# A change to a kernel

A Trainium2 kernel in raw Bass. Each change is traced through the code before it is run; then its result is given, and at the end why.

## The inputs

From the reference program:

~~~python
D_MODEL = 1024
BATCH = 1
SEQ = 512
DEPTH = 2
CTX_LEN = 256
GRID_W = 64
HEAD_DIM = 64
D_MIX = D_MODEL
GROUP_W = D_MIX // 4
Q_BLOCK = 128
ROPE_THETA = 10000.0
NORM_EPS = 1e-6
D_FF = 2816
MLA_HEADS = 4
MLA_Q_RANK = 256
MLA_KV_RANK = 128
MLA_NOPE = 64
MLA_ROPE = 32
MLA_V = 64
RWKV_HEADS = 4
RWKV_N = 64
RWKV_W_LORA = 32
RWKV_A_LORA = 32
RWKV_G_LORA = 64
RWKV_LNX_EPS = 64e-5
NA_HEADS = 4
NA_WIN_R = 8
NA_WIN_C = 16
GQA_Q_HEADS = 4
GQA_KV_HEADS = 2
MLA_COLS = MLA_Q_RANK + MLA_KV_RANK + MLA_ROPE
RWKV_COLS = 3 * GROUP_W + 2 * RWKV_W_LORA + 2 * RWKV_A_LORA + RWKV_G_LORA
NA_COLS = 3 * GROUP_W
GQA_COLS = (GQA_Q_HEADS + 2 * GQA_KV_HEADS) * HEAD_DIM
N_IN_COLS = MLA_COLS + RWKV_COLS + NA_COLS + GQA_COLS
MIX_SPLITS = [MLA_COLS, MLA_COLS + RWKV_COLS, MLA_COLS + RWKV_COLS + NA_COLS]
kernel_name = 'hybrid_parallel_group_diffusion_trunk'
~~~

The reference program's inputs, by name, type and shape:

~~~text
x: float32 [1, 512, 1024]
c: float32 [1, 1024]
ctx: float32 [1, 256, 1024]
c_ctx: float32 [1024]
w_mod: float32 [2, 1024, 9216]
b_mod: float32 [2, 9216]
norm_ffn1: float32 [2, 1024]
ffn1_w_gu: float32 [2, 1024, 5632]
ffn1_w_down: float32 [2, 2816, 1024]
norm_mix: float32 [2, 1024]
w_in: float32 [2, 1024, 2656]
w_out: float32 [2, 1024, 1024]
mla_q_norm: float32 [2, 256]
mla_kv_norm: float32 [2, 128]
mla_w_uq: float32 [2, 256, 384]
mla_w_ukv: float32 [2, 128, 512]
mla_qn: float32 [2, 96]
mla_kn: float32 [2, 96]
rwkv_shift: float32 [2, 2, 960]
rwkv_w0: float32 [2, 2, 256]
rwkv_w2: float32 [2, 2, 32, 256]
rwkv_a0: float32 [2, 2, 256]
rwkv_a2: float32 [2, 2, 32, 256]
rwkv_g2: float32 [2, 64, 256]
rwkv_k_k: float32 [2, 256]
rwkv_k_a: float32 [2, 256]
rwkv_r_k: float32 [2, 4, 64]
rwkv_lnx_g: float32 [2, 256]
rwkv_lnx_b: float32 [2, 256]
na_qn: float32 [2, 64]
na_kn: float32 [2, 64]
na_rpb: float32 [2, 4, 15, 31]
gqa_qn: float32 [2, 64]
gqa_kn: float32 [2, 64]
norm_ffn2: float32 [2, 1024]
ffn2_w_gu: float32 [2, 1024, 5632]
ffn2_w_down: float32 [2, 2816, 1024]
~~~

## The kernel

This version passes the check below. Parts that the changes do not touch are left out, as marked.

~~~python
from contextlib import ExitStack
import numpy as np
import concourse.bass as bass
from concourse import mybir
F32 = mybir.dt.float32
F32R = mybir.dt.float32r
ACT = mybir.ActivationFunctionType
ALU = mybir.AluOpType
AXX = mybir.AxisListType.X
P = 128
D_MODEL, SEQ, CTX, DEPTH, D_FF = 1024, 512, 256, 2, 2816
GRID_W, GRID_R, HEAD = 64, 8, 64
# ... lines 13 to 26 left out
G_DECAY = float(np.exp(-0.5))
MASKED = -1e30
U_QC, U_KV, U_KR, U_RW, U_WA, U_GD, U_NQ, U_NK, U_GQ, U_GK = 0, 2, 3, 4, 10, 11, 12, 14, 18, 20
# ... lines 30 to 40 left out
CONSTS = ["ident", "ones", "ones64", "center64", "rot_g", "rot_m", "ident2", "sel_sums", "spread_a", "spread_b", "spread_c"]
class Signal:
    def __init__(self, sem, first=0):
        self.sem, self.base = sem, first
    def at(self, n):
        return self.base + n
    def phase_end(self, n):
        self.base += n
def build_trunk(nc, A):
    with ExitStack() as ctx:
        start = (nc.sbuf_base + 63) // 64 * 64
        R_H = start
        R_N = R_H + KD * NT * 4
# ... lines 54 to 61 left out
        def at(name, shape, off, dt=F32):
            return nc.alloc_sbuf_tensor_at(name, shape, dt, offset=off)
# ... lines 64 to 69 left out
        TOK = NT * 4
# ... lines 71 to 73 left out
        mix = at("mix", [P, KD, NT], R_N)
# ... lines 75 to 86 left out
        K_ = {n: const[:, i, :] for i, n in enumerate(CONSTS)}
# ... lines 88 to 91 left out
        small = tmp("small", [P, 16])
# ... lines 93 to 98 left out
        gate, glu = out_sb
# ... lines 100 to 108 left out
        ps = ctx.enter_context(nc.psum_tensor("ps", [P, 8, 512], F32))
# ... lines 110 to 120 left out
        def sem(name, first=0):
# ... lines 122 to 148 left out
        EPS, LN_Q64, LN_Q96, EPS_KK, EPS_LNX, FOLD, LN_HALF, HALF_COL, HEAD_INV, HEAD_EPS, HEAD_LNC = 0, 1, 2, 3, 4, 5, 7, 8, 9, 10, 11
        STRIPES = 4
        SMALL = [1e-6, float(np.log(HEAD ** -0.5)), float(np.log(MLA_D ** -0.5)), 1e-12, 64e-5]
        def col(name, j=0, rows=slice(0, P)):
            a = COLS[name][0] + j
            return cols_all[rows, layer[0], a:a + 1]
# ... lines 155 to 278 left out
                    act.dma_start(small[:, :], A["small"]).then_inc(setup_loaded.sem, 16)
# ... lines 280 to 349 left out
        def gained_hi(act, tile, nt, mid=False):
            for span, w in tokens_of(nt):
                mm = act.activation(hn_hi[:, bass.ds(tile, 1), moved(span, mid)].rearrange("p a t -> p (a t)"),
                                    h[:, bass.ds(tile, 1), span].rearrange("p a t -> p (a t)"), ACT.Identity,
                                    scale=moda[:, w, bass.ds(tile, 1)])
# ... lines 355 to 365 left out
        def rstd_act(act, nt, half, mid=False):
            act.wait_ge(ms_ready.sem, ms_ready.at(1))
            act.activation(lnv[:, 0:nt].rearrange("p (a t) -> p a t", a=2), sum_view(nt), ACT.Ln,
                           bias=small[:, EPS:EPS + 1], scale=1.0 / D_MODEL).then_inc(ln_done.sem, 1)
            act.wait_ge(ln_done.sem, ln_done.at(1))
            for span in ([slice(0, nt)] if not mid else [LAT, CTXT]):
                mm = act.activation(rstd[:, moved(span, mid)], lnv[:, span], ACT.Exp, scale=-0.5,
                                    bias=small[:, LN_HALF:LN_HALF + 1] if half else 0.0)
# ... lines 374 to 423 left out
        def ffn(l, which, nt, following, mod_plan=None, more=True, fresh=False, nxt=None):
# ... lines 425 to 430 left out
            with nc.Block() as block:
# ... lines 432 to 460 left out
                def _(act):
# ... lines 462 to 470 left out
                    def gate_up(i, half, last):
# ... lines 472 to 477 left out
                        for span, w in tokens_of(nt):
                            mm = act.activation(gate[:, span], gate[:, span], ACT.Identity,
                                                bias=gate[:, nt + w:nt + w + 1])
# ... lines 481 to 655 left out
        def ffn_seven(l, which, following, mod_plan, fresh, nxt):
# ... lines 657 to 790 left out
            with nc.Block() as block:
# ... lines 792 to 1010 left out
                def _(dve):
# ... lines 1012 to 1015 left out
                    def gate_lo_made(n):
                        dve.wait_ge(slot_hi_ready.sem, slot_hi_ready.at(hi_at["gate", n]))
# ... lines 1018 to 1165 left out
                    def scaled(n, s):
                        dve.wait_ge(*product_at(n, ("gate", "up")[s]))
                        dve.tensor_tensor((gate, glu)[s][:, 0:NTX], plain_ps(n, s), rstd[:, 0:NTX], ALU.mult).then_inc(combined.sem, 1)
# ... lines 1169 to 1358 left out
        def in_proj(l, mj0, nt):
# ... lines 1360 to 1365 left out
            wide = [i for i in range(pairs) if i not in narrow]
# ... lines 1367 to 1372 left out
            with nc.Block() as block:
# ... lines 1374 to 1414 left out
                def _(dve):
# ... lines 1416 to 1419 left out
                    def scale(i, s):
# ... lines 1421 to 1457 left out
        def out_proj(l, nt, following, nxt, spread):
            pairs = KD // 2
            COND_BANKS = (4, 6)
            with nc.Block() as block:
# ... lines 1462 to 1471 left out
                def _(act):
                    split_hi(act, 0, KD, 0)
                    for k in range(KD):
                        act.activation(g_hi[:, k, 0:nt], mix[:, k, 0:nt], ACT.Copy).then_inc(mix_hi_ready.sem, 1)
# ... lines 1476 to 1531 left out
        bias = tmp("bias", [P, 4, 3, 256])
# ... lines 1533 to 1568 left out
        def qkv(l, nt):
# ... lines 1570 to 1572 left out
            slots = [psf[:, 1024 * i:1024 * i + NT] for i in range(3)]
# ... lines 1574 to 1580 left out
            Q = slice(0, nt)
# ... lines 1582 to 1608 left out
            with nc.Block() as block:
                @block.sync
                def _(sp):
                    sp.dma_start(rope[:, :, :], A["rope"]).then_inc(mix_loaded.sem, 16)
                    sp.dma_start(bias[:, :, :, :], A["bias"][l]).then_inc(mix_loaded.sem, 16)
# ... lines 1614 to 1616 left out
                def _(act):
                    def square(x, t):
# ... lines 1619 to 1622 left out
                        act.activation(hsq[b % N_HSQ][:, 0:t.shape[-1]], t, ACT.Square).then_inc(hsq_ready.sem, 1)
                    def q_nope(j, use, n):
# ... lines 1625 to 1630 left out
                        act.activation(q_mla[2 * j + 1][0:MLA_NOPE, Q], x[half(1), Q], ACT.Copy).then_inc(slot_freed[use % 3].sem, 1)
                    def k_nope(j, use, n):
# ... lines 1633 to 1635 left out
                        act.activation(kn_raw[j][:, :], x, ACT.Copy).then_inc(slot_freed[use % 3].sem, 1)
                    def rstds(rows, last, n):
                        t = Q if rows == QUERIES else slice(0, NT)
                        act.wait_ge(hsq_summed.sem, sums_until(last))
                        act.activation(head_ln[rows, t], sq_sums[rows, t], ACT.Ln, bias=small[rows, HEAD_EPS:HEAD_EPS + 1],
                                       scale=small[rows, HEAD_INV:HEAD_INV + 1]).then_inc(head_ln_done.sem, 1)
                        act.wait_ge(head_ln_done.sem, head_ln_done.at(n))
                        act.activation(rstd_rows[rows, t], head_ln[rows, t], ACT.Exp, scale=-0.5,
                                       bias=small[rows, HEAD_LNC:HEAD_LNC + 1]).then_inc(head_rstd_ready.sem, 1)
# ... lines 1645 to 1652 left out
                    act.activation(head_ln[:, :], slots[U_KV_SUM % 3], ACT.Ln, bias=small[:, EPS:EPS + 1],
                                   scale=1.0 / P).then_inc(slot_freed[U_KV_SUM % 3].sem, 1)
                    act.wait_ge(*freed(U_KV_SUM))
                    act.activation(kv_rstd[:, :], head_ln[:, :], ACT.Exp, scale=-0.5).then_inc(head_rstd_ready.sem, 1)
# ... lines 1657 to 1660 left out
                    act.activation(q_rope[:, Q], slots[U_QR % 3][:, Q], ACT.Copy, scale=col("mqr")).then_inc(slot_freed[U_QR % 3].sem, 1)
# ... lines 1662 to 1680 left out
                    for n, b in enumerate(TURNED_BY_ACT):
                        act.wait_ge(v_turned.sem, v_turned.at(b + 1))
                        dst, src = turned_out(b)
                        act.activation(dst, src, ACT.Copy).then_inc(slot_freed[U_TURN[b] % 3].sem, 1)
# ... lines 1685 to 1799 left out
                def _(dve):
                    def gained(x, t, g):
                        t = t[:, Q] if x in IN_QUERIES else t
                        dve.wait_ge(hsq_ready.sem, hsq_ready.at(sq_at[x] + 1))
                        dve.tensor_scalar(t, t, g, None, ALU.mult).then_inc(rope_gained.sem, 1)
# ... lines 1805 to 1823 left out
                    def values_out(use, n, t0):
                        dve.wait_ge(proj_ready.sem, proj_ready.at(n))
                        dve.tensor_copy(v_mla[:, t0:t0 + 3, :].rearrange("p a b -> p (a b)"),
                                        slots[use % 3]).then_inc(slot_freed[use % 3].sem, 1)
# ... lines 1828 to 1836 left out
                    dve.tensor_tensor(gain_pair[:, 1:2], col("mqn"), col("mkn"), ALU.mult).then_inc(gains_ready.sem, 1)
# ... lines 1838 to 1865 left out
                    dve.tensor_copy(head_rstd[:, 0:nt // P, :].rearrange("p t c -> p (t c)"),
                                    slots[U_STATS % 3][:, 0:nt // P * N_STAT]).then_inc(slot_freed[U_STATS % 3].sem, 1)
# ... lines 1868 to 1889 left out
        def attention(l, nt):
# ... lines 1891 to 1941 left out
            with nc.Block() as block:
                @block.tensor
                def _(pe):
# ... lines 1945 to 1966 left out
                    def weigh(n):
# ... lines 1968 to 1978 left out
                        pe.transpose(ps[:, 6 + n % 2, P:2 * P], sums_wide[:, n % 2, :], K_["ident"]).then_inc(pv_ready.sem, 1)
# ... lines 1980 to 2001 left out
                def _(act):
                    def exps(n, i):
# ... lines 2004 to 2006 left out
                        if scaled_by_act(n):
                            act.activation(stats[:, b:b + 1], stats[:, 12 + b:13 + b], ACT.Copy,
                                           scale=head_rstd[:, qt, stat:stat + 1]).then_inc(max_scaled.sem, 1)
# ... lines 2010 to 2014 left out
                        act.activation(probs[:, b, 0:nk], ps_s(n, i), ACT.Exp, bias=stats[:, b:b + 1],
                                       scale=head_rstd[:, qt, stat:stat + 1],
                                       accum_out=stats[:, 4 + b:5 + b]).then_inc(exp_ready[i].sem, 1)
                    def copy_first(n, i):
# ... lines 2019 to 2021 left out
                        copy_turned(n, i, 0, lambda o, x: act.activation(o, x, ACT.Copy)).then_inc(probs_t_ready[0].sem, 1)
                    def copy_sums(n):
# ... lines 2024 to 2026 left out
                        act.activation(sums_inv[:, n % 2, :], ps[:, 6 + n % 2, P:2 * P], ACT.Copy).then_inc(sums_spread.sem, 1)
                    for n in range(N + 2):
# ... lines 2029 to 2041 left out
                        if n == 0:
                            act.wait_ge(v_turned.sem, v_turned.at(1))
                            act.activation(v_na[:, 0:8, P:2 * P], late_out(8, 8), ACT.Copy).then_inc(v_na_copied.sem, 1)
# ... lines 2045 to 2047 left out
                def _(pool):
                    pool.wait_ge(keep_ready.sem, keep_ready.at(2))
                    own = 0
                    for n in range(SHIFTED):
# ... lines 2052 to 2054 left out
                        wide = lambda c: c.broadcast_to([P, width])
# ... lines 2056 to 2059 left out
                        pool.tensor_tensor(t, t, wide(keep[:, n:n + 1]), ALU.mult).then_inc(shift_step.sem, 1)
# ... lines 2061 to 2069 left out
                def _(dve):
# ... lines 2071 to 2101 left out
                    def invert_sums(n):
# ... lines 2103 to 2107 left out
                        dve.reciprocal(sums_wide[:, n % 2, :].rearrange("p (a b) -> p a b", b=HEAD),
                                       stats[:, 4 + b:6 + b].rearrange("p (a b) -> p a b", b=1).broadcast_to(
                                           [P, 2, HEAD])).then_inc(sum_inverted.sem, 1)
# ... lines 2111 to 2153 left out
        lora = tmp("lora", [P, 512])
# ... lines 2155 to 2175 left out
        y_sum = [at(f"y_sum{i}", [P, NT], R_N + (2 + i) * TOK) for i in range(2)]
# ... lines 2177 to 2185 left out
        features, features_end, rest_ready = sem("features"), sem("features_to_end"), sem("rest_ready")
# ... lines 2187 to 2190 left out
        x_ready, xt_ready, t_ready = ([sem(f"{n}{g}") for g in range(3)] for n in ("x_ready", "xt_ready", "t_ready"))
# ... lines 2192 to 2195 left out
        chunk_ready, reff_ready, yloc_added, trans_ready = (
# ... lines 2197 to 2200 left out
        fin_ps, fin_v, fin_a = sem("final_products"), sem("final_vector"), sem("final_scalar")
        def rwkv(l, nt, following):
            ROUNDS = [(hp, d) for hp in range(2) for d in range(2)]
            K_OF, R_OF, V_OF = U_RW + 2, U_RW, U_RW + 4
            slots = [psf[:, i * 1024:i * 1024 + NT] for i in range(4)]
            GROUPS, LEVELS = 3, 6
            UG = UNITS // GROUPS
            STEPS, BLOCKS = GROUPS * (LEVELS - 1), GROUPS * LEVELS
            PER_GROUP = LEVELS - 1
# ... lines 2210 to 2221 left out
            out_spans = spans if nt == NT else ((0, SEQ),)
            Q = slice(0, nt)
# ... lines 2224 to 2234 left out
            def feature_products(eng, link, r):
# ... lines 2236 to 2263 left out
                eng.tensor_tensor(bk_end[:, 0, :], bk_end[:, 0, :], f[2][:, :], ALU.mult).then_inc(features_end.sem, 1)
            def first_features(dve, link):
# ... lines 2266 to 2280 left out
                dve.tensor_tensor(kk_n[:, 0, :], kk_n[:, 0, :], y_sum[0][:, :], ALU.mult).then_inc(kk_raw.sem, 1)
# ... lines 2282 to 2292 left out
                dve.tensor_tensor(kk_n[:, 1, :], kk_n[:, 1, :], y_sum[1][:, :], ALU.mult).then_inc(kk_raw.sem, 1)
            def add_diagonal(pool, r, g):
                eye = K_["ident2"][:, 0:CH].rearrange("p (a b) -> p a b", a=1).broadcast_to([P, UG, CH])
                pool.wait_ge(wkv_masked.sem, wkv_masked.at(r * NTT + 2 * g + 2))
                pool.tensor_tensor(sc[:, of_group(g), 0, :], sc[:, of_group(g), 0, :], eye, ALU.add).then_inc(diag_ready.sem, 1)
            def place_decay(pool, r):
                i2 = K_["ident2"][:, 0:CH].rearrange("p (a b) -> p a b", a=1).broadcast_to([P, NCH, CH])
# ... lines 2300 to 2304 left out
            def first_ends(pool, link):
# ... lines 2306 to 2309 left out
                link(pool.tensor_copy(kd_sum[0][:, :], f[1][:, :]))
# ... lines 2311 to 2313 left out
                link(pool.tensor_tensor(bk_end[:, 1, :], bk_end[:, 0, :], f[1][:, :], ALU.mult))
                pool.tensor_tensor(bk_end[:, 0, :], bk_end[:, 0, :], f[2][:, :], ALU.mult).then_inc(features_end.sem, 1)
# ... lines 2316 to 2324 left out
            with nc.Block() as block:
                @block.sync
                def _(sp):
                    sp.dma_start(lora[:, :], A["lora"][l]).then_inc(lora_loaded.sem, 16)
# ... lines 2329 to 2333 left out
                def _(act):
                    own = [0]
                    def link(ins):
                        own[0] += 1
                        ins.then_inc(a_step.sem, 1)
                        act.wait_ge(a_step.sem, a_step.at(own[0]))
                    act.activation(u[0:64, U_WA, :], u[0:64, U_WA, :], ACT.Tanh).then_inc(tanh_done.sem, 1)
                    act.activation(u[0:64, U_GD, Q], u[0:64, U_GD, Q], ACT.Tanh, scale=0.5).then_inc(tanh_done.sem, 1)
                    half = small[:, HALF_COL:HALF_COL + 1]
                    def gate_tanhs(r, i):
                        hp, d = ROUNDS[r]
                        act.wait_ge(lora_ready.sem, lora_ready.at(2 * r + i + 1))
                        if r >= 1:
                            act.wait_ge(features_end.sem, features_end.at(r))
                        c = 4 * i + 2 * d + hp
                        act.activation(f[i][:, :], slots[0] if r >= 1 else slots[i], ACT.Tanh, scale=0.5,
                                       bias=half_bias[:, c:c + 1]).then_inc(gate_tanh.sem, 1)
                    def gate_decay(r):
                        act.wait_ge(gate_tanh.sem, gate_tanh.at(2 * r + 1))
                        act.activation(f[2][:, :], f[0][:, :], ACT.Identity, scale=0.5, bias=half).then_inc(gate_parts.sem, 1)
                    def gate_rate(r):
                        act.wait_ge(gate_tanh.sem, gate_tanh.at(2 * r + 2))
                        act.wait_ge(gate_parts.sem, gate_parts.at(3 * r + 1))
                        act.activation(f[0][:, :], f[1][:, :], ACT.Identity, scale=0.5, bias=half).then_inc(gate_parts.sem, 1)
                    def gate_key(r):
                        hp = ROUNDS[r][0]
                        act.wait_ge(gate_parts.sem, gate_parts.at(3 * r + 2))
                        act.activation(f[1][:, :], f[1][:, :], ACT.Identity, scale=half_ka[:, hp:hp + 1],
                                       bias=ka_mid[:, hp:hp + 1]).then_inc(gate_parts.sem, 1)
                    def key_norm(hp):
                        act.wait_ge(sums_ready.sem, sums_ready.at(hp + 1))
                        link(act.activation(y_sum[hp][:, :], slots[2 + hp], ACT.Ln, bias=small[:, EPS_KK:EPS_KK + 1]))
                        act.activation(y_sum[hp][:, :], y_sum[hp][:, :], ACT.Exp, scale=-0.5).then_inc(rsq_ready.sem, 1)
                    def spans_of(r):
                        return (f[4], f[3], f[5]) if ROUNDS[r][1] == 0 else (f[5], f[6], f[4])
                    def decay_through(r):
                        act.wait_ge(exps_in.sem, exps_in.at(r + 1))
                        act.activation(ar[:, 1 + r % 2, :], spans_of(r)[1][:, :], ACT.Exp,
                                       scale=-G_DECAY).then_inc(exps_out.sem, 1)
                    def growth(r):
                        act.activation(bk[:, 0, :], spans_of(r)[1][:, :], ACT.Exp, scale=G_DECAY).then_inc(exps_out.sem, 1)
                    def decay_before(r):
                        if r >= 1:
                            act.wait_ge(*turn_done(r - 1, 1))
                        act.activation(ar[:, 0, :], spans_of(r)[0][:, :], ACT.Exp, scale=-G_DECAY).then_inc(exps_out.sem, 1)
                    def decays_on(r):
                        if r >= 1:
                            act.wait_ge(*turn_done(r - 1, 3))
                        act.activation(bk_end[:, 0, :], spans_of(r)[2][:, :], ACT.Exp, scale=-G_DECAY).then_inc(exps_out.sem, 1)
                        act.activation(chunk_decay[:, r % 2, :], f[3][:, CH - 1::CH], ACT.Exp,
                                       scale=-G_DECAY).then_inc(exps_out.sem, 1)
                    def copy_values(hp):
                        act.wait_ge(nat_turned.sem, nat_turned.at(hp + 1))
                        act.activation(v_rw[hp][:, :, :].rearrange("p a b -> p (a b)"), slots[0], ACT.Copy).then_inc(nat_copied.sem, 1)
                    def copy_natural(r):
                        act.wait_ge(*turn_done(r, 1))
                        act.activation(a_mv[:, :, 0:64], slots[0].rearrange("p (a b) -> p a b", b=64),
                                       ACT.Copy).then_inc(nat_copied.sem, 1)
                    def transpose_out(r, li, g):
                        act.wait_ge(step_ready.sem, step_ready.at(r * STEPS + GROUPS * (li - 1) + g + 1))
                        done = xt_ready[g] if li < LEVELS - 1 else inverted
                        act.activation(xt_inv[:, of_group(g), :], in_bank(BANK_XT[g]), ACT.Copy).then_inc(done.sem, 1)
                    def w_out(r, g):
# ... lines 2397 to 2402 stand in the diff
                    act.preload_act_table_set("natural_log_exp_and_others")
                    key_norm(0)
                    decay_through(0)
                    growth(0)
                    decay_before(0)
                    copy_values(0)
                    key_norm(1)
                    copy_values(1)
                    act.wait_ge(rest_ready.sem, rest_ready.at(1))
                    decays_on(0)
                    for r, (hp, d) in enumerate(ROUNDS):
                        more = r + 1 < len(ROUNDS)
# ... lines 2415 to 2424 stand in the diff
                            gate_rate(r + 1)
                        transpose_out(r, 3, 0)
                        if more:
                            gate_key(r + 1)
# ... lines 2429 to 2441 left out
                            decay_before(r + 1)
                        w_out(r, 2)
                        if more:
                            decays_on(r + 1)
# ... lines 2446 to 2460 stand in the diff
                        hp, d = ROUNDS[r]
                        q = slice(64 * i + 32 * d, 64 * i + 32 * d + 32)
                        for a, e in spans:
                            mm = pe.matmul(out[:, a:e], lora[q, hp * P:(hp + 1) * P], u[q, U_WA, a:e],
                                           start=True, stop=True)
                        mm.then_inc(lora_ready.sem, 1)
                    def turn_tile(src):
                        for tt in range(NTT):
                            t = slice(tt * P, (tt + 1) * P)
                            mm = pe.transpose(slots[0][:, t], src[:, t], K_["ident"])
# ... lines 2471 to 2473 left out
                    def score_tile(r, tt):
                        if tt == 0:
                            pe.wait_ge(features.sem, features.at(r + 1))
                        if r >= 1 and tt == 0:
                            pe.wait_ge(reff_ready.sem, reff_ready.at(r))
# ... lines 2479 to 2486 left out
                    def first_step(r, g):
# ... lines 2488 to 2490 left out
                        for i, n in enumerate(units(g)):
                            for b in range(2):
                                pe.matmul(in_bank(BANK_X[g])[hr(b), i, :], sc[hr(b), n, 0, :], K_["ident"][hr(b), hr(b)],
                                          start=True, stop=True)
                        for b in range(2):
                            mm = pe.matmul(ps[hr(1 - b), BANK_XT[g], 0:UG * CH], K_["ident"][hr(b), hr(b)],
                                           sc[hr(b), of_group(g), 0, :], start=True, stop=True)
                        mm.then_inc(lx_ready.sem, 1)
                    def block_product(r, k, g):
                        pe.wait_ge(diag_ready.sem, diag_ready.at(GROUPS * r + g + 1))
                        pe.wait_ge(x_ready[g].sem, k + x_ready[g].at(r * PER_GROUP + 1))
# ... lines 2502 to 2506 left out
                    def step_products(r, k, g, last=False):
                        pe.wait_ge(*(mv_copied.sem, mv_copied.at(GROUPS * r + g + 1)) if last else
                                   (x_ready[g].sem, x_ready[g].at(r * PER_GROUP + 1)))
                        pe.wait_ge(t_ready[g].sem, k + t_ready[g].at(r * PER_GROUP + 1))
                        if not last:
                            pe.wait_ge(xt_ready[g].sem, k + xt_ready[g].at(r * PER_GROUP + 1))
# ... lines 2513 to 2520 left out
                    def values_product(r, g):
                        pe.wait_ge(xt_ready[g].sem, xt_ready[g].at((r + 1) * PER_GROUP))
                        for i, n in enumerate(units(g)):
                            for b in range(2):
# ... lines 2525 to 2530 stand in the diff
                        low_rank(0, i, slots[i])
                    for hp in range(2):
                        pe.wait_ge(kk_squared.sem, kk_squared.at(hp + 1))
                        for a, e in spans:
                            mm = pe.matmul(slots[2 + hp][:, a:e], K_["ones64"], y_sum[hp][:, a:e], start=True, stop=True)
                        mm.then_inc(sums_ready.sem, 1)
                    pe.wait_ge(gate_tanh.sem, gate_tanh.at(2))
                    turn_tile(u[:, V_OF, :])
                    pe.wait_ge(*values_done(0))
                    turn_tile(u[:, V_OF + 1, :])
# ... lines 2541 to 2545 left out
                    for r, (hp, d) in enumerate(ROUNDS):
                        more = r + 1 < len(ROUNDS)
                        first_step(r, 2)
                        block_product(r, 0, 0)
                        block_product(r, 0, 1)
                        if r >= 1:
                            pe.wait_ge(round_done.sem, round_done.at(r))
                        else:
# ... lines 2554 to 2565 stand in the diff
                                block_product(r, k, g)
                            for g in range(GROUPS):
# ... lines 2568 to 2573 stand in the diff
                            values_product(r, g)
                        for g in range(GROUPS):
                            step_products(r, LEVELS - 2, g, True)
                        pe.wait_ge(*nat_done(r))
                        pe.wait_ge(features_end.sem, features_end.at(r + 1))
# ... lines 2579 to 2619 left out
                        def outputs(i):
                            c = slice(order[i] * CH, (order[i] + 1) * CH)
                            for j in range(2):
                                mm = pe.matmul(slots[0][hr(j), c], states[hr(j), i, :], r_eff[hr(j), c], start=True, stop=True)
# ... lines 2624 to 2631 left out
                        for i in range(1, NCH):
# ... lines 2633 to 2639 left out
                            if i == 4:
                                pe.wait_ge(yloc_added.sem, yloc_added.at(r + 1))
                                pe.wait_ge(reff_ready.sem, reff_ready.at(r + 1))
                            for n in OUTPUTS_AT.get(i, ()):
                                if n in with_output:
                                    outputs(n)
                            if i + 1 < NCH - 1:
                                addends(i + 1)
                            if more and i in SCORES_AT:
# ... lines 2649 to 2672 stand in the diff
                    def link(ins):
                        own[0] += 1
                        ins.then_inc(v_step.sem, 1)
                        dve.wait_ge(v_step.sem, v_step.at(own[0]))
# ... lines 2677 to 2681 left out
                    for hp in range(2):
                        dve.tensor_scalar(kk_n[:, hp, :], u[:, K_OF + hp, :], col("kk", hp), None,
                                          ALU.mult).then_inc(kk_raw.sem, 1)
                    dve.wait_ge(tanh_done.sem, tanh_done.at(2))
                    dve.tensor_scalar(u[0:64, U_GD, Q], u[0:64, U_GD, Q], 0.5, 0.5, ALU.mult,
                                      ALU.add).then_inc(tanh_done.sem, 1)
                    dve.wait_ge(scan_loaded.sem, scan_loaded.at(16))
                    first_features(dve, link)
                    dve.wait_ge(mix_loaded.sem, mix_loaded.at(16))
                    def mask_scores(r):
                        d = ROUNDS[r][1]
# ... lines 2693 to 2699 left out
                    def add_outputs(r):
                        hp = ROUNDS[r][0]
                        dve.wait_ge(y_ready.sem, y_ready.at(r + 1))
                        dve.wait_ge(yloc_added.sem, yloc_added.at(r + 1))
                        dve.tensor_tensor(y_sum[hp][:, Q], slots[0][:, Q], y_sum[hp][:, Q], ALU.add).then_inc(round_done.sem, 1)
                    def level_mask(r, k):
                        return masks[:, ROUNDS[r][1], 4 + k:5 + k, :].broadcast_to([P, UG, CH])
                    def first_inverse(r, g):
                        dve.wait_ge(lx_ready.sem, lx_ready.at(r * BLOCKS + g + 1))
                        dve.tensor_tensor(x_inv[:, of_group(g), :], level_mask(r, 0), in_bank(BANK_X[g]),
                                          ALU.mult).then_inc(x_ready[g].sem, 1)
                    def first_transpose(r, g):
                        dve.tensor_tensor(xt_inv[:, of_group(g), :], level_mask(r, 1), in_bank(BANK_XT[g]),
                                          ALU.mult).then_inc(xt_ready[g].sem, 1)
                    def inverse_out(r, li, g):
                        dve.wait_ge(step_ready.sem, step_ready.at(r * STEPS + GROUPS * (li - 1) + g + 1))
                        dve.tensor_copy(x_inv[:, of_group(g), :], in_bank(BANK_X[g])).then_inc(x_ready[g].sem, 1)
                    def less_product(r, li, g):
                        dve.wait_ge(lx_ready.sem, lx_ready.at(r * BLOCKS + GROUPS * li + g + 1))
                        dve.tensor_tensor(lx[:, of_group(g), :], level_mask(r, li + 1), in_bank(BANK_X[g]),
                                          ALU.mult).then_inc(t_ready[g].sem, 1)
# ... lines 2721 to 2724 left out
                    def end_out(r, i, dst):
                        dve.wait_ge(*turn_done(r, i))
                        dve.tensor_copy(dst[:, :, :].rearrange("p a b -> p (a b)"), slots[0]).then_inc(end_copied.sem, 1)
# ... lines 2728 to 2731 left out
                    for r, (hp, d) in enumerate(ROUNDS):
                        if r >= 1:
                            add_outputs(r - 1)
# ... lines 2735 to 2741 left out
                        if r + 1 < len(ROUNDS):
# ... lines 2743 to 2757 left out
                        if r == len(ROUNDS) - 1:
                            dve.wait_ge(exps_out.sem, exps_out.at(5 * r + 5))
                            dve.wait_ge(features_end.sem, features_end.at(r + 1))
                            for k in range(2):
                                dve.scalar_tensor_tensor(out=f[4 + k][:, Q], in0=u[:, R_OF + k, Q], scalar=col("rk", k),
                                                         in1=kd_sum[k][:, Q], op0=ALU.mult, op1=ALU.mult).then_inc(fin_v.sem, 1)
# ... lines 2764 to 2769 left out
                        dve.tensor_tensor(chunked(r_eff[:, Q]), by_chunk(6, OUT_TT), chunked(ar[:, 1 + r % 2, Q]),
                                          ALU.add).then_inc(reff_ready.sem, 1)
                        if d == 0:
                            dve.tensor_copy(chunked(y_sum[hp][:, Q]), by_chunk(0, OUT_TT)).then_inc(yloc_added.sem, 1)
                        else:
                            dve.tensor_tensor(chunked(y_sum[hp][:, Q]), by_chunk(0, OUT_TT), chunked(y_sum[hp][:, Q]),
                                              ALU.add).then_inc(yloc_added.sem, 1)
                        if r + 1 < len(ROUNDS):
                            mask_scores(r + 1)
# ... lines 2779 to 2804 stand in the diff
                    own = [0]
                    def link(ins):
                        own[0] += 1
                        ins.then_inc(p_step.sem, 1)
                        pool.wait_ge(p_step.sem, p_step.at(own[0]))
                    for hp in range(2):
                        pool.wait_ge(kk_raw.sem, kk_raw.at(hp + 1))
                        pool.tensor_tensor(y_sum[hp][:, :], kk_n[:, hp, :], kk_n[:, hp, :], ALU.mult).then_inc(kk_squared.sem, 1)
                    pool.wait_ge(mix_loaded.sem, mix_loaded.at(16))
                    first_ends(pool, link)
                    for r in range(1, len(ROUNDS)):
                        feature_products(pool, link, r)
# ... lines 2817 to 2821 left out
            for x, n in ((lora_loaded, 16), (scan_loaded, 16), (mix_loaded, 16), (a_step, LINKS_A), (v_step, own_v[0]), (p_step, own_p[0]),
                         (tanh_done, 3), (rest_ready, 1), (halves_ready, 3), (kk_squared, 2), (kk_raw, 4), (rsq_ready, 2), (sums_ready, 2), (lora_ready, 8), (gate_tanh, 8),
                         (gate_parts, 12), (decay_summed, 4), (exps_in, 4), (exps_out, 20), (features, 4), (features_end, 4),
                         (nat_turned, 14), (nat_copied, 6), (end_copied, 8),
                         (wkv_scores, 4 * NTT), (wkv_masked, 4 * NTT), (diag_ready, 4 * GROUPS), (decay_placed, 4), (lx_ready, 4 * BLOCKS),
                         (step_ready, 4 * STEPS), (inverted, 4 * GROUPS),
# ... lines 2828 to 2834 stand in the diff
            with nc.Block() as block:
                @block.sync
                def _(sp):
                    sp.dma_start(A["yT"], h[:, :, LAT]).then_inc(stored.sem, 16)
                    sp.wait_ge(stored.sem, 16)
# ... lines 2840 to 2876 left out
def layout(x, c, ctx, c_ctx, w_mod, b_mod, norm_ffn1, ffn1_w_gu, ffn1_w_down, norm_mix, w_in, w_out,
# ... lines 2878 to 2901 left out
    gq = w_in[:, :, g0:g0 + 256].reshape(L, D_MODEL, 4, HEAD)[:, :, [0, 2, 1, 3]].reshape(L, D_MODEL, 256)
# ... lines 2903 to 2905 left out
    go = w_out[:, 768:].reshape(L, 4, HEAD, D_MODEL)[:, [0, 2, 1, 3]].reshape(L, 256, D_MODEL)
# ... lines 2907 to 2910 left out
    parts = {"n1": norm_ffn1, "nm": norm_mix, "n2": norm_ffn2, "bmod": b_mod, "mq": mla_q_norm, "mkv": mla_kv_norm,
             "mu0": sh[:, 0], "mu1": sh[:, 1], "w0": rwkv_w0.reshape(L, -1), "a0": rwkv_a0.reshape(L, -1),
             "kk": rwkv_k_k, "ka": rwkv_k_a, "rk": rwkv_r_k.reshape(L, -1), "lg": rwkv_lnx_g, "lb": rwkv_lnx_b,
# ... lines 2914 to 2923 left out
    A["lora"] = np.ascontiguousarray(np.concatenate([
# ... lines 2925 to 2927 left out
    col, row = np.arange(P) // GRID_R, np.arange(P) % GRID_R
    kcol, krow = np.arange(256) // GRID_R, np.arange(256) % GRID_R
    for v, (g, w) in enumerate(((0, 0), (1, 8), (3, 32))):
        for p in range(P):
            q = 16 * g + col[p]
# ... lines 2933 to 2938 left out
def constants():
# ... lines 2940 to 2944 left out
        at = offset
# ... lines 2946 to 2970 left out
    small = np.zeros((P, 16), f)
    small[:, 0:5] = np.array([1e-6, np.log(HEAD ** -0.5), np.log(MLA_D ** -0.5), 1e-12, 64e-5])
    small[[0, 32, 64, 96], 5] = 1
    small[[1, 33, 65, 97], 6] = 1
# ... lines 2975 to 3002 left out
        before = (i[:, None] < i[None, :]) if d == 0 else (i[:, None] > i[None, :])
# ... lines 3004 to 3025 left out
~~~

## The check

Each version is built for the chip and then run in the instruction-level simulator with its race detector on. The run must end, and the outputs must be finite and agree with the reference within bounds. A version can fail by a data race, a semaphore race, a deadlock, NaN or inf, wrong values, a read of memory that it has not written, or a refusal by the build. The simulator fills memory that was never written with NaN and refuses most reads of bytes that still belong to an earlier tile.

## Change 1, to the kernel above

~~~diff
--- before.py
+++ after.py
@@ -2397,6 +2397,14 @@
                         act.wait_ge(w_ready.sem, w_ready.at(GROUPS * r + g + 1))
                         act.activation(neg_w[:, of_group(g), :], ps[:, 2 + g, :].rearrange("p (a b) -> p a b", b=P),
                                        ACT.Copy, scale=-1.0).then_inc(w_copied.sem, 1)
+                    def squared(hp, x, wides):
+                        act.wait_ge(fin_ps.sem, fin_ps.at(wides))
+                        act.activation(f[2 + hp][:, Q], x[:, Q], ACT.Square).then_inc(fin_a.sem, 1)
+                    def inverse_root(hp, x, wides):
+                        act.wait_ge(fin_ps.sem, fin_ps.at(wides))
+                        link(act.activation(f[2 + hp][:, Q], x[:, Q], ACT.Ln, bias=small[:, EPS_LNX:EPS_LNX + 1],
+                                            scale=1.0 / HEAD))
+                        act.activation(f[2 + hp][:, Q], f[2 + hp][:, Q], ACT.Exp, scale=-0.5).then_inc(fin_a.sem, 1)
                     act.wait_ge(halves_ready.sem, halves_ready.at(3))
                     for i in range(2):
                         gate_tanhs(0, i)
@@ -2415,10 +2423,17 @@
                         if more:
                             gate_tanhs(r + 1, 0)
                             gate_decay(r + 1)
+                        else:
+                            act.preload_act_table_set("natural_log_exp_and_others")
+                            act.wait_ge(features_end.sem, features_end.at(4))
+                            squared(0, slots[0], 1)
+                            act.activation(f[0][:, Q], slots[0][:, Q], ACT.Copy, scale=col("lg", 0)).then_inc(fin_a.sem, 1)
                         for g in range(GROUPS):
                             transpose_out(r, 1, g)
                         if more:
                             gate_tanhs(r + 1, 1)
+                        else:
+                            inverse_root(0, slots[0], 2)
                         for g in range(GROUPS):
                             transpose_out(r, 2, g)
                         if more:
@@ -2446,15 +2461,8 @@
                         for i in range(NCH - 1):
                             act.wait_ge(state_mm.sem, state_mm.at(r * (NCH - 1) + i + 1))
                             act.activation(states[:, i + 1, :], state_bank(i), ACT.Copy).then_inc(state_ready.sem, 1)
-                    act.preload_act_table_set("natural_log_exp_and_others")
-                    for hp in range(2):
-                        act.wait_ge(fin_ps.sem, fin_ps.at(3 + hp))
-                        act.activation(f[2 + hp][:, Q], slots[1 - hp][:, Q], ACT.Square).then_inc(fin_a.sem, 1)
-                    for hp in range(2):
-                        act.wait_ge(fin_ps.sem, fin_ps.at(5 + 2 * hp))
-                        link(act.activation(f[2 + hp][:, Q], slots[1 - hp][:, Q], ACT.Ln, bias=small[:, EPS_LNX:EPS_LNX + 1],
-                                            scale=1.0 / HEAD))
-                        act.activation(f[2 + hp][:, Q], f[2 + hp][:, Q], ACT.Exp, scale=-0.5).then_inc(fin_a.sem, 1)
+                    squared(1, slots[2], 4)
+                    inverse_root(1, slots[0], 6)
                 @block.tensor
                 def _(pe):
                     def low_rank(r, i, out):
@@ -2525,6 +2533,10 @@
                                 mm = pe.matmul(ps[hr(b), BANK_XT[g], (UG + i) * CH:(UG + i + 1) * CH], sc[hr(b), n, 2, :],
                                                v_rw[ROUNDS[r][0]][hr(b), n // 2, hr(n % 2)], start=True, stop=True)
                         mm.then_inc(mv_ready.sem, 1)
+                    def wide(out, w, x):
+                        for a, e in out_spans:
+                            mm = pe.matmul(out[:, a:e], w, x[:, a:e], start=True, stop=True)
+                        mm.then_inc(fin_ps.sem, 1)
                     pe.wait_ge(tanh_done.sem, tanh_done.at(1))
                     pe.wait_ge(lora_loaded.sem, lora_loaded.at(16))
                     for i in range(2):
@@ -2554,12 +2566,17 @@
                             pe.wait_ge(*values_done(1))
                         if more:
                             low_rank(r + 1, 0, slots[0])
+                        else:
+                            wide(slots[0], K_["center64"], y_sum[0])
                         block_product(r, 0, 2)
                         for g in range(GROUPS):
                             step_products(r, 0, g)
                         if more:
                             pe.wait_ge(gate_tanh.sem, gate_tanh.at(2 * (r + 1) + 1))
                             low_rank(r + 1, 1, slots[0])
+                        else:
+                            pe.wait_ge(fin_a.sem, fin_a.at(2))
+                            wide(slots[0], K_["ones64"], f[2])
                         with pe.Fori(1, LEVELS - 2) as k:
                             pe.to_reg(k + x_ready[0].at(r * PER_GROUP + 1))
                             for g in range(GROUPS):
@@ -2568,6 +2585,8 @@
                                 step_products(r, k, g)
                         if more:
                             pe.wait_ge(gate_tanh.sem, gate_tanh.at(2 * (r + 1) + 2))
+                        else:
+                            pe.wait_ge(fin_a.sem, fin_a.at(3))
                         turn(1)
                         for g in range(GROUPS):
                             block_product(r, LEVELS - 2, g)
@@ -2649,24 +2668,20 @@
                                 score_tile(r + 1, SCORES_AT[i])
                             if more and i in FIRST_AT:
                                 first_step(r + 1, FIRST_AT[i])
-                    def wide(out, w, x):
-                        for a, e in out_spans:
-                            mm = pe.matmul(out[:, a:e], w, x[:, a:e], start=True, stop=True)
-                        mm.then_inc(fin_ps.sem, 1)
-                    pe.wait_ge(reff_ready.sem, reff_ready.at(4))
+                    def gate(hp, out):
+                        wide(out, lora[0:64, 256 + hp * P:256 + (hp + 1) * P], u[0:64, U_GD, :])
                     pe.wait_ge(tanh_done.sem, tanh_done.at(3))
-                    for hp in range(2):
-                        pe.wait_ge(fin_v.sem, fin_v.at(hp + 1))
-                        wide(slots[2 + hp], K_["ones64"], f[4 + hp])
-                    wide(slots[1], K_["center64"], y_sum[0])
+                    pe.wait_ge(fin_v.sem, fin_v.at(2))
+                    wide(slots[3], K_["ones64"], f[4])
                     pe.wait_ge(round_done.sem, round_done.at(4))
-                    wide(slots[0], K_["center64"], y_sum[1])
-                    for hp in range(2):
-                        pe.wait_ge(fin_a.sem, fin_a.at(hp + 1))
-                        pe.wait_ge(fin_v.sem, fin_v.at(5 + hp))
-                        wide(slots[1 - hp], K_["ones64"], f[2 + hp])
-                        pe.wait_ge(fin_v.sem, fin_v.at(3 + hp))
-                        wide(slots[2 + hp], lora[0:64, 256 + hp * P:256 + (hp + 1) * P], u[0:64, U_GD, :])
+                    wide(slots[2], K_["center64"], y_sum[1])
+                    wide(slots[1], K_["ones64"], f[5])
+                    pe.wait_ge(fin_a.sem, fin_a.at(4))
+                    wide(slots[0], K_["ones64"], f[3])
+                    pe.wait_ge(fin_v.sem, fin_v.at(4))
+                    gate(0, slots[2])
+                    pe.wait_ge(fin_v.sem, fin_v.at(3))
+                    gate(1, slots[3])
                 @block.vector
                 def _(dve):
                     own = [0]
@@ -2779,26 +2794,30 @@
                             for g in range(2):
                                 first_inverse(r + 1, g)
                                 first_transpose(r + 1, g)
-                    add_outputs(len(ROUNDS) - 1)
-                    def gained(hp):
-                        dve.wait_ge(fin_a.sem, fin_a.at(1 + hp))
-                        dve.tensor_scalar(f[hp][:, Q], slots[1 - hp][:, Q], col("lg", hp), None, ALU.mult).then_inc(fin_v.sem, 1)
-                    def bonus(hp):
-                        dve.wait_ge(fin_ps.sem, fin_ps.at(1 + hp))
-                        dve.tensor_tensor(f[4 + hp][:, Q], slots[2 + hp][:, Q], u[:, V_OF + hp, Q], ALU.mult).then_inc(fin_v.sem, 1)
-                    for hp in range(2):
-                        bonus(hp)
-                    for hp in range(2):
-                        gained(hp)
-                    for hp in range(2):
-                        dve.wait_ge(fin_v.sem, fin_v.at(5 + hp))
-                        dve.wait_ge(fin_a.sem, fin_a.at(3 + hp))
+                    def normalised(hp, rooted):
+                        dve.wait_ge(fin_a.sem, fin_a.at(rooted))
                         link(dve.tensor_tensor(f[hp][:, Q], f[hp][:, Q], f[2 + hp][:, Q], ALU.mult))
-                        dve.wait_ge(fin_v.sem, fin_v.at(3 + hp))
+                    def bonus(hp, x, wides):
+                        dve.wait_ge(fin_ps.sem, fin_ps.at(wides))
+                        dve.tensor_tensor(f[4 + hp][:, Q], x[:, Q], u[:, V_OF + hp, Q], ALU.mult).then_inc(fin_v.sem, 1)
+                    def with_bonus(hp, added):
+                        dve.wait_ge(fin_v.sem, fin_v.at(added))
                         link(dve.scalar_tensor_tensor(out=f[hp][:, Q], in0=f[hp][:, Q], scalar=col("lb", hp),
                                                       in1=f[4 + hp][:, Q], op0=ALU.add, op1=ALU.add))
-                        dve.wait_ge(fin_ps.sem, fin_ps.at(6 + 2 * hp))
-                        dve.tensor_tensor(mix[:, 2 + hp, Q], f[hp][:, Q], slots[2 + hp][:, Q], ALU.mult).then_inc(fin_v.sem, 1)
+                    def gated(hp, x, wides):
+                        dve.wait_ge(fin_ps.sem, fin_ps.at(wides))
+                        dve.tensor_tensor(mix[:, 2 + hp, Q], f[hp][:, Q], x[:, Q], ALU.mult).then_inc(fin_v.sem, 1)
+                    normalised(0, 3)
+                    add_outputs(len(ROUNDS) - 1)
+                    bonus(0, slots[3], 3)
+                    dve.wait_ge(fin_a.sem, fin_a.at(4))
+                    dve.tensor_scalar(f[1][:, Q], slots[2][:, Q], col("lg", 1), None, ALU.mult).then_inc(fin_v.sem, 1)
+                    with_bonus(0, 3)
+                    bonus(1, slots[1], 5)
+                    gated(0, slots[2], 7)
+                    normalised(1, 5)
+                    with_bonus(1, 5)
+                    gated(1, slots[3], 8)
                     own_v[0] = own[0]
                 @block.gpsimd
                 def _(pool):
@@ -2828,7 +2847,7 @@
                          (mv_ready, 4 * GROUPS), (mv_copied, 4 * GROUPS), (w_ready, 4 * GROUPS), (w_copied, 4 * GROUPS),
                          (chunk_ready, 8), (reff_ready, 4), (yloc_added, 4), (trans_ready, 4),
                          (state_ready, 4 * NCH), (state_mm, 4 * (NCH - 1)), (addends_ready, 4 * (NCH - 2)), (y_ready, 4), (round_done, 4),
-                         (fin_ps, 8), (fin_v, 8), (fin_a, 4), *((x, 4 * PER_GROUP) for x in x_ready + xt_ready + t_ready)):
+                         (fin_ps, 8), (fin_v, 7), (fin_a, 5), *((x, 4 * PER_GROUP) for x in x_ready + xt_ready + t_ready)):
                 x.phase_end(n)
         own_v, own_p = [0], [0]
         def store():
~~~

### Trace

1. The diff, hunk by hunk.
   - ACT helpers `squared` and `inverse_root`: f[2+hp], `fin_ps` waits, `fin_a` increments, one `link` each root.
   - ACT loop, r=3 `else`: table preload, wait on `features_end`, square of slots[0] into f[2], scaled Copy into f[0]; later the root for head pair 0.
   - ACT tail: old four-part tail replaced by `squared(1, slots[2], 4)` and `inverse_root(1, slots[0], 6)`.
   - PE: `wide` moved up; in r=3 it fills slots[0] twice, where `low_rank` stands in other rounds; a `fin_a` 3 wait goes before `turn(1)`.
   - PE tail: six products in a new order over slots 3, 2, 1, 0, 2, 3; the `reff_ready` wait is removed.
   - DVE tail: `normalised`, `bonus`, `with_bonus`, `gated` in a new order.
   - Totals: `fin_ps` 8, `fin_v` 7, `fin_a` 5.

2. Counts of `fin_ps`, incremented by PE only. 1: center64 of y_sum[0] into slots[0]. 2: ones64 of f[2] into slots[0]. 3: f[4] into slots[3]. 4: y_sum[1] into slots[2]. 5: f[5] into slots[1]. 6: f[3] into slots[0]. 7: gate 0 into slots[2]. 8: gate 1 into slots[3]. The waits ask 1, 2, 4, 6 on ACT and 3, 5, 7, 8 on DVE; each names its own product.

3. Counts of `fin_a`, from ACT: 1 square f[2], 2 Copy f[0], 3 Exp f[2], 4 square f[3], 5 Exp f[3]. `fin_v`, from DVE: 1 and 2 in the k loop of r=3, 3 `bonus(0)`, 4 the `tensor_scalar` into f[1], 5 `bonus(1)`, 6 and 7 the two `gated`. Totals 5 and 7 match the `phase_end` list. ACT links: two in `key_norm`, two in `inverse_root`, as two and two before, so LINKS_A keeps its value. DVE's total is taken from `own[0]`.

4. Is y_sum[0] final when PE reads it at r=3? ROUNDS is (0,0),(0,1),(1,0),(1,1). Head pair 0 gets its last addition from `add_outputs(1)`, `round_done` 2. PE has passed `round_done.at(3)` in this round. Rounds 2 and 3 write y_sum[1] only. The same wait says that DVE's `add_outputs(2)` has left slots[0], banks 0 and 1.

5. Are banks 0 and 1 free between there and `turn(1)`? Rounds 0 to 2 put `low_rank(r + 1, 0/1, slots[0])` at exactly these two points with the same neighbours. The bank definitions are left out, but the products around them run with slots[0] in use in those rounds. Second write: PE waits `fin_a.at(2)`, so both ACT readers are complete. `turn(1)` then waits `fin_a.at(3)`; that Exp comes after a link on the Ln that reads slots[0].

6. Can ACT overwrite f[2] and f[0] while Pool still reads them? ACT waits `features_end.at(4)`, incremented by the last feature product of r=3, `bk_end * f[2]`. For an earlier round the same event is what `gate_tanhs(r + 1, 0)` waits for before writing f[0], with f[2] written right after. Pool's other reads of f[0] lie in left-out lines, but within the same `feature_products` sequence. The printed DVE work of r=3 needs f[4], f[5], u and kd_sum. `decay_through(3)` has already waited `exps_in` 4, so the scans over f[2] are done.

7. Could the new waits close a cycle? ACT: `fin_ps` 1 needs PE past `round_done` 3 and `block_product(3,0,0..1)`, which wait on `diag_ready` and `x_ready`, from Pool and DVE. `features_end` 4 needs `decays_on(3)`, which ACT issued in iteration 2. PE then issues `block_product(3,0,2)` and the k=0 `step_products`, waiting on `xt_ready` at its first value, made by DVE in `first_transpose`. At `fin_a` 2, ACT stands before `transpose_out(3,1,g)`, so nothing PE has yet to issue is needed. PE issues product 2 and enters the Fori; ACT does the three transposes of level 1, then `inverse_root(0)` with `fin_ps` 2 already issued, then level 2. Fori k=1 needs the level-1 `xt_ready`, which precedes the root. k=2 needs level 2, after the root, whose only inputs are already issued. No cycle.

8. The removed `reff_ready.at(4)` guarded banks 6 and 7, which DVE reads through `by_chunk(6, OUT_TT)`. In r=3, at `i == 4`, PE runs `pe.wait_ge(reff_ready.sem, reff_ready.at(r + 1))` and the `yloc_added` wait. NCH is 768/64 = 12, so i reaches 4 and value 4 has been waited for. State banks: the exact ones are left out, yet the old tail also wrote slots 2, 3 and 1 right after the loop with no ACT wait; the removed lines before those writes were `reff_ready`, `tanh_done`, and `fin_v` 1 and 2. The new tail keeps `tanh_done` 3 and `fin_v` 2. Nothing else was lost.

9. Tail reuse of banks. slots[0] for product 6: its last reader is `add_outputs(3)`, covered by `round_done` 4. Operand f[3]: `fin_a` 4. slots[2] for gate 0: ACT's square is covered by `fin_a` 4, DVE's `tensor_scalar` by `fin_v` 4. slots[3] for gate 1: `bonus(0)` is `fin_v` 3. Do ACT and DVE read banks 4 and 5 together? The Trainium skill's page "PSUM — Partial Sum Buffer" makes even two reads of one bank and quadrant by two engines a collision. DVE first runs `dve.wait_ge(fin_a.sem, fin_a.at(4))`, so they are ordered. Elsewhere the engines stand on different slots, each a separate bank pair, or are ordered by waits: `add_outputs(3)` and ACT's later Ln both read slots[0], and PE waits for `round_done` 4 before product 6, for which the Ln waits.

10. DVE chains. The Trainium skill's page "VectorE: DVE Perf Modes" says the DRAIN does not make a same-engine read-after-write safe. `normalised(0,3)`: f[0] and f[2] come from ACT, covered by 3, then a link. `with_bonus(0,3)` waits for f[4] and links; `gated(0)` follows. What about f[1], written at `fin_v` 4 and read by `normalised(1,5)`, which has no `fin_v` wait? `gated(0)` before it waited `fin_ps` 7, and PE issued product 7 after `fin_v.at(4)`. The completion is therefore ordered. `with_bonus(1,5)` waits for f[5] and reads the linked f[1].

11. `y_sum[i]` sits at R_N + (2+i)*TOK, the bytes of `mix[:, 2 + i]`. `gated(0)` overwrites y_sum[0] after product 1 has completed, since `normalised(0, 3)` already depends on it; `gated(1)` overwrites y_sum[1] after product 4, with `fin_ps` 8 passed. f[4] and f[5] are rewritten in place only after products 3 and 5. The Ln over f[2] waits for product 2, that over f[3] for product 6, each having consumed the squares.

12. Tables and operands. Does a later ACT function of r=3 need another set? `more` is false, so no Tanh follows; Copy, Square, Ln and Exp remain. Copy with a column scale is already used for `col("mqr")`. `gate` in PE shadows the outer buffer inside that function only, and its printed lines never use the buffer. No operand moves to GpSimd and no PSUM write comes from DMA.

13. Values. Pair 0: centered y times lg in f[0], times exp(-0.5 ln(sum/64 + eps)), plus lb and bonus, times the gate; pair 1 the same with f[1]. Pairing holds: bonus 0 from slots[3] (f[4]), bonus 1 from slots[1] (f[5]), gates in 2 and 3. With nt=512, Q and `out_spans` agree.

14. Weighing. No wait is short, no cycle appears, and the arithmetic is unchanged. The riskiest new access is ACT writing f[2] and f[0] in the middle of round 3; `act.wait_ge(features_end.sem, features_end.at(4))` closes it. The left-out bank map and Pool lines leave a small doubt. The forecast is that the version passes.

Verdict before the run: it passes the check (chance of passing: 88 in 100).

### Result

The version passed the check.

## Why change 1 passed

A near version failed with a data race:

~~~text
PsumBankConflict: PSUM bank conflict (core 0): Activation READ(ps) and the earlier DVE READ(ps) both use PSUM bank 4, partitions 0-31, and nothing orders them: the earlier instruction is DVE instruction #1375 and engine Activation is only synchronized with DVE instructions through #1373.
[cut]
~~~

From that version to this one:

~~~diff
--- before.py
+++ after.py
@@ -2463,5 +2463,5 @@
                             act.activation(states[:, i + 1, :], state_bank(i), ACT.Copy).then_inc(state_ready.sem, 1)
                     squared(1, slots[2], 4)
-                    inverse_root(1, slots[2], 6)
+                    inverse_root(1, slots[0], 6)
                 @block.tensor
                 def _(pe):
@@ -2678,7 +2678,7 @@
                     wide(slots[1], K_["ones64"], f[5])
                     pe.wait_ge(fin_a.sem, fin_a.at(4))
+                    wide(slots[0], K_["ones64"], f[3])
                     pe.wait_ge(fin_v.sem, fin_v.at(4))
-                    wide(slots[2], K_["ones64"], f[3])
-                    gate(0, slots[0])
+                    gate(0, slots[2])
                     pe.wait_ge(fin_v.sem, fin_v.at(3))
                     gate(1, slots[3])
@@ -2811,9 +2811,9 @@
                     add_outputs(len(ROUNDS) - 1)
                     bonus(0, slots[3], 3)
-                    dve.wait_ge(fin_ps.sem, fin_ps.at(4))
+                    dve.wait_ge(fin_a.sem, fin_a.at(4))
                     dve.tensor_scalar(f[1][:, Q], slots[2][:, Q], col("lg", 1), None, ALU.mult).then_inc(fin_v.sem, 1)
                     with_bonus(0, 3)
                     bonus(1, slots[1], 5)
-                    gated(0, slots[0], 7)
+                    gated(0, slots[2], 7)
                     normalised(1, 5)
                     with_bonus(1, 5)
~~~

The easiest place to break is bank 4. `wide(slots[2], K_["center64"], y_sum[1])` is product 4, and both ACT, in `squared(1, slots[2], 4)`, and DVE, in the `tensor_scalar` into `f[1]`, read its output. In this version DVE first runs `dve.wait_ge(fin_a.sem, fin_a.at(4))`. The fourth `fin_a` increment is the completion of that Square, so the two reads cannot overlap.

The near version had `dve.wait_ge(fin_ps.sem, fin_ps.at(4))` there. That is the same product ACT waits for, so it orders both reads after the matmul but not against each other. The message reports an Activation READ and a DVE READ on bank 4 with nothing ordering them. It names only DVE #1375, so the pair is likely the Square and this `tensor_scalar`. The near version's later Ln on `slots[2]` waited for product 6, which PE issued after `fin_v.at(4)`, so the Ln was already ordered behind the `tensor_scalar`.

The deciding rule comes from the message, and the Trainium skill's page "PSUM — Partial Sum Buffer" agrees: two engines on one bank and quadrant collide, read against read included. Gate 0 can reuse `slots[2]` because PE has waited for `fin_a.at(4)` and `fin_v.at(4)`, which cover both readers.

The trace in hindsight. The forecast was right. Step 9 decided it: it asked whether ACT and DVE read banks 4 and 5 together and closed this with the `fin_a.at(4)` wait, the line the near version lacked.

Step 8 is false where it lists `tanh_done` among "the removed lines before those writes". The line `pe.wait_ge(tanh_done.sem, tanh_done.at(3))` is unchanged context; the removed waits there are `reff_ready` 4 and the `fin_v` loop for 1 and 2.

Steps 5, 6 and 8 rested partly on left-out lines: the bank map, Pool's reads and the scans over `f[2]`. The simulator pass settles, for that check, the doubts about bank sharing and Pool reads. Chip behaviour was not run.

To carry over. When a reordered tail lets ScalarE and VectorE both read one matmul's PSUM output, check that one reader waits for the other's completion. A shared wait on the matmul does not order two reads of one bank and quadrant.
